# A change to a kernel

A Trainium2 kernel in Tile for eight cores. Each change is traced through the code before it is run; then its result is given, and at the end why.

## The inputs

From the reference program:

~~~python
D_MODEL = 2048
BATCH = 1
SEQ = 512
DEPTH = 1
PLE_DIM = 256
HEAD_DIM = 128
ATTN_HEADS = 8
RET_HEADS = 8
ATTN_WIDTH = ATTN_HEADS * HEAD_DIM
RET_WIDTH = RET_HEADS * HEAD_DIM
MIX_WIDTH = ATTN_WIDTH + RET_WIDTH
IN_COLS = 3 * ATTN_WIDTH + 4 * RET_WIDTH
D_FF = -(-(8 * D_MODEL) // (3 * 256)) * 256
MOBA_BLOCK = 256
MOBA_TOPK = 3
MOBA_Q_CHUNK = 32
RET_CHUNK = 128
ROPE_THETA = 10000.0
RMS_EPS = 1e-6
NEG_INF = -1e30
kernel_name = "hymba_moba_retnet_hybrid_layer"
_drawn_inputs = setup_float32
def setup_float32(seed: int = 0) -> dict:
    key = jax.random.key(0)
    ks = jax.random.split(key, 20)
    f32 = jnp.float32
    nrm = lambda k, shape, fan: jax.random.normal(k, shape, f32) * (fan ** -0.5)
    gain = lambda k, shape: 1.0 + 0.05 * jax.random.normal(k, shape, f32)
    return {
        "x": jax.random.normal(ks[0], (BATCH, SEQ, D_MODEL), f32),
        "p": jax.random.normal(ks[1], (DEPTH, BATCH, SEQ, PLE_DIM), f32),
        "g_mix": gain(ks[2], (DEPTH, D_MODEL)),
        "w_in": nrm(ks[3], (DEPTH, D_MODEL, IN_COLS), D_MODEL),
        "q_norm": gain(ks[4], (DEPTH, HEAD_DIM)),
        "k_norm": gain(ks[5], (DEPTH, HEAD_DIM)),
        "g_ret": gain(ks[6], (DEPTH, RET_WIDTH)),
        "w_o": nrm(ks[7], (DEPTH, MIX_WIDTH, D_MODEL), MIX_WIDTH),
        "g_ffn": gain(ks[8], (DEPTH, D_MODEL)),
        "w_gate": nrm(ks[9], (DEPTH, D_MODEL, D_FF), D_MODEL),
        "w_up": nrm(ks[10], (DEPTH, D_MODEL, D_FF), D_MODEL),
        "w_down": nrm(ks[11], (DEPTH, D_FF, D_MODEL), D_FF),
        "g_ple": gain(ks[12], (DEPTH, D_MODEL)),
        "w_ple_gate": nrm(ks[13], (DEPTH, D_MODEL, D_MODEL), D_MODEL),
        "b_ple_gate": 0.01 * jax.random.normal(ks[14], (DEPTH, D_MODEL), f32),
        "w_ple_proj": nrm(ks[15], (DEPTH, PLE_DIM, D_MODEL), PLE_DIM),
    }
def setup_float32(seed=0):
    import zlib
    import numpy as np
    out = dict(_drawn_inputs(seed))
    spreads = {}
    factors = {'q_norm': 8.0, 'k_norm': 8.0, 'g_ret': 2.746, 'g_ple': 23.881, 'b_ple_gate': 200.0}
    for name, (base, spread) in spreads.items():
        noise = np.random.default_rng([zlib.crc32(name.encode()), seed]).standard_normal(out[name].shape)
        drawn = base * np.exp(spread * noise) if base else spread * noise
        out[name] = __import__('jax').numpy.asarray(drawn.astype(out[name].dtype))
    for name, factor in factors.items():
        out[name] = (out[name] * factor).astype(out[name].dtype)
    return out
def setup_inputs():
    return {k: jnp.asarray(v).astype(jnp.bfloat16) for k, v in setup_float32(0).items()}
~~~

## The kernel

This version passes the check below.

~~~python
import numpy as np
from concourse import bass, mybir
GROUPS = [list(range(8))]
ALL = ("core_a", "core_b", "hbm")
BF = mybir.dt.bfloat16
F32 = mybir.dt.float32
ACT = mybir.ActivationFunctionType
ALU = mybir.AluOpType
AXX = mybir.AxisListType.X
P = 128
NT = 4
EPS = 1e-6
NEG = -1e30
def input_shard_spec():
    return {
        "x": (None, None, ALL),
        "w_in": (None, None, ALL),
        "g_mix": (None, ALL),
        "w_o": (None, None, ALL),
        "w_gate": (None, None, ALL),
        "w_up": (None, None, ALL),
        "w_down": (None, ALL, None),
        "w_ple_gate": (None, None, ALL),
        "w_ple_proj": (None, None, ALL),
        "g_ffn": (None, ALL),
        "g_ple": (None, ALL),
        "b_ple_gate": (None, ALL),
        "g_ret": (None, ALL),
    }
def _rope_tables():
    pos = np.arange(512, dtype=np.float32)
    fa = np.power(np.float32(10000.0), -np.arange(0, 128, 2, dtype=np.float32) / np.float32(128))
    fr = np.power(np.float32(10000.0), -np.linspace(0.0, 1.0, 64, dtype=np.float32))
    out = []
    for f in (fa, fr):
        ang = (pos[:, None] * f[None, :].astype(np.float32)).astype(np.float32)
        out += [np.cos(ang), np.sin(ang)]
    tab = np.stack(out, axis=1).astype(np.float32)
    return np.ascontiguousarray(tab.reshape(NT, P, 4 * 64).transpose(1, 0, 2).reshape(P, -1))
def _consts():
    q = np.arange(P)
    mask = np.where(q[None, :] > q[:, None], np.float32(NEG), np.float32(0.0))
    h = np.arange(8, dtype=np.float32)
    lg = np.log(1.0 - np.power(2.0, -5.0 - h)).astype(np.float32)
    lg = np.broadcast_to(lg, (P, 8)).copy().view(np.uint16).view(mybir.dt.np(BF))
    return np.concatenate([np.concatenate([np.eye(P, dtype=np.float32), mask], axis=1).astype(mybir.dt.np(BF)), lg], axis=1)
def kernel(tc, ins, outs):
    nc = tc.nc
    v, s, pe, sp = nc.vector, nc.scalar, nc.tensor, nc.sync
    out = outs[0][0]
    x = ins["x"][0]
    rope_d = nc.inline_tensor(_rope_tables(), name="rope_tab")
    const_d = nc.inline_tensor(_consts(), name="const_tab")
    from contextlib import ExitStack
    with ExitStack() as es:
        wp = es.enter_context(tc.sbuf_pool(name="weights", bufs=1))
        wsh = es.enter_context(tc.sbuf_pool(name="wshared", bufs=16))
        cp = es.enter_context(tc.sbuf_pool(name="consts", bufs=1))
        w1 = es.enter_context(tc.sbuf_pool(name="work1", bufs=1))
        wk = es.enter_context(tc.sbuf_pool(name="work", bufs=2))
        bg = es.enter_context(tc.sbuf_pool(name="big", bufs=10))
        ps = es.enter_context(tc.psum_pool(name="psum", bufs=8))
        def big(shape, dt=BF):
            return bg.tile(shape, dt, name="big", tag="big")
        def bank(dt=F32):
            return ps.tile([P, 512 if dt == F32 else 1024], dt, name="bank", tag="bank")
        order = [[("x", 0), ("x", 1), ("z", 0), ("z", 1), ("x", 2), ("mix", 0)], [("z", 2), ("x1", 0), ("mix", 1)], [("x1", 1), ("z", 3), ("mix", 2)],
                 [("rs", 0)], [("x1", 2), ("x2", 0), ("mix", 3)], [("rs", 1)], [("x1", 3), ("o", 0), ("x2", 1)], [("rs", 2)],
                 [("o", 1), ("x2", 2)], [("aa", 0), ("aa", 1), ("xh", 0), ("xh", 1), ("st", 3), ("o", 2), ("o", 3)]]
        opened = {}
        def open_next():
            if not order or order[0][0][0] == "rs":
                return
            dsts = [[big([P, 8, {"o": 256, "mix": 256, "aa": 128, "z": 128, "xh": 128, "st": 1}.get(kind, 258)], F32 if kind in ("z", "st") else BF)
                     for _ in range(2 if (kind, t) == ("x", 2) else 1)] for kind, t in order[0]]
            cm = tc.collective(replica_groups=GROUPS, shared_outs=[d_[:] for dst in dsts for d_ in dst], sems=len(dsts))
            cc = cm.__enter__()
            for key, dst, sem in zip(order[0], dsts, cc.sems):
                opened[key] = [cm, cc, dst, sem, 0]
        def send(kind, t, *srcs):
            e = opened[kind, t]
            how = {"rearrange": "R p S f -> S p R f"} if kind in ("aa", "z") else {"repeat": "R p f -> S p R f"}
            e[4] = sum(e[1].remote_dma_broadcast_einops(d_[:], src, remote_sem=e[3], **how) for d_, src in zip(e[2], srcs))
        def recv(kind, t):
            cm, cc, dst, sem, inc = opened.pop((kind, t))
            cc.wait_inc(sem, inc, acquire=[d_[:] for d_ in dst])
            if not opened:
                cm.__exit__(None, None, None)
                order.pop(0)
                open_next()
            return dst if len(dst) > 1 else dst[0]
        def gather(kind, t, src):
            send(kind, t, src)
            return recv(kind, t)
        def reduce_scatter(t, dst, src):
            assert order.pop(0) == [("rs", t)]
            with tc.collective(replica_groups=GROUPS, shared_outs=[dst], shared_ins=[src], sems=1) as cc:
                (recv,) = cc.sems
                inc = cc.remote_dma_broadcast_einops(dst, src, remote_sem=recv, reduce="R p S n -> S p n", op=ALU.add)
                cc.wait_inc(recv, inc, acquire=[dst], acquire_for_writing=[src])
            open_next()
        xown = cp.tile([P, NT, 256], BF, name="xown")
        sp.dma_start(out=xown[:], in_=x.rearrange("(t p) c -> p t c", p=P))
        cst = cp.tile([P, 272], BF, name="cst")
        s.dma_start(out=cst[:], in_=const_d[:, :])
        gv = cp.tile([8, P], BF, name="gv")
        gvm = cp.tile([2, P], BF, name="gvm")
        sp.dma_start(out=gvm[:], in_=ins["g_mix"][0].rearrange("(k p) -> k p", p=P))
        warm_in = cp.tile([P, 1], F32, name="warm_in")
        v.memset(warm_in[:], 0.0)
        s.activation(warm_in[:], warm_in[:], ACT.Square)
        qkg = cp.tile([P, 2, P], BF, name="qkg")
        bple = cp.tile([P, 256], BF, name="bple")
        win = [wsh.tile([P, 7, P], BF, name="wsh", tag="wsh") for k in range(16)]
        wv = ins["w_in"][0].rearrange("(k p) (s c) -> k p s c", p=P, s=7)
        paced, win_dma = [], []
        SYNC = mybir.DependencyInfo(mybir.DependencyClass.Sync, mybir.DependencyReason.DATA)
        def load(dst, src, depth=5):
            i = sp.dma_start(out=dst, in_=src)
            i = getattr(i, "ins", i)
            if len(paced) >= depth:
                tc.add_manual_dep(i, paced[-depth].name, SYNC, reason="pace the bulk loads")
            paced.append(i)
            return i
        for k in range(16):
            win_dma.append(load(win[k][:], wv[k], 3 if k < 6 else 4))
            if k == 10:
                for r, n in enumerate(("g_ffn", "g_ple")):
                    sp.dma_start(out=gv[2 * r : 2 * r + 2, :], in_=ins[n][0].rearrange("(k p) -> k p", p=P))
                sp.dma_start(out=gv[4:5, :], in_=ins["g_ret"][:, :])
        rope = cp.tile([P, NT, 2, 2, 64], F32, name="rope")
        rope2 = rope[:].rearrange("p t a b f -> p (t a b f)")
        apid, vpid = s.partition_id(), v.partition_id()
        asend = {j: ((apid * 7 + j) & 7) * P for j in range(7)}
        vsend = {j: ((vpid * 7 + j) & 7) * P for j in (3, 4, 5, 6, 7)}
        arecv = {i: ((((apid + (i + 1)) >> 3) + i) & 7) * P for i in range(7)}
        vrecv = {i: ((((vpid + (i + 1)) >> 3) + i) & 7) * P for i in range(2)}
        wo = [wp.tile([P, 4, 256], BF, name=f"wo{i}") for i in range(4)]
        wgu = [wp.tile([P, 2, 704], BF, name=f"wgu{k}") for k in range(16)]
        decay = cp.tile([P, NT, P], F32, name="decay")
        def load_mid():
            i = load(rope2[:, 0:256], rope_d[:, 0:256], 4)
            tc.add_manual_dep(i, last_copy[0].name, SYNC, reason="these loads behind the first exchange of heads")
            sp.dma_start(out=qkg[:, 0, :], in_=ins["q_norm"][0].partition_broadcast(P))
            sp.dma_start(out=qkg[:, 1, :], in_=ins["k_norm"][0].partition_broadcast(P))
            wov = ins["w_o"][0].rearrange("(k p) c -> p k c", p=P)
            for i in range(4):
                load(wo[i][:], wov[:, 4 * i : 4 * i + 4, :], 4)
                if i == 1:
                    load(rope2[:, 256:512], rope_d[:, 256:512], 4)
            for a, n in enumerate(("w_gate", "w_up")):
                if a == 1:
                    load(rope2[:, 512:768], rope_d[:, 512:768])
                for k in range(16):
                    load(wgu[k][:, a, :], ins[n][0][k * P : (k + 1) * P, :], 4 + a)
            load(rope2[:, 768:1024], rope_d[:, 768:1024])
        wtl = [wp.tile([P, P], BF, name=f"wtl{k}") for k in range(16)]
        def build_tail(a):
            for k in range(16):
                nc.gpsimd.tensor_copy(wtl[k][:, 64 * a : 64 * a + 64], wgu[k][:, a, 640:704])
        rel = decay
        def build_rel():
            nc.gpsimd.iota(rel[:], [[-P, NT], [1, P]], base=P * (NT - 1), channel_multiplier=-1, allow_small_or_imprecise_dtypes=True)
            nc.gpsimd.affine_select(rel[:, NT - 1, :], rel[:, NT - 1, :], [[1, P]], ALU.is_ge, 1e6, base=0, channel_multiplier=-1)
        def build_decay():
            lg = cp.tile([P, 2], F32, name="lg")
            v.memset(lg[:, 1:2], -0.5 * float(np.log(128.0)))
            s.copy(lg[:, 0:1], cst[:, 256:272].bitcast(F32)[:, bass.ds(apid, 1)])
            s.activation(decay[:].rearrange("p a c -> p (a c)"), rel[:].rearrange("p a c -> p (a c)"), ACT.Exp, bias=lg[:, 1:2], scale=lg[:, 0:1])
        wd = {}
        wd5 = [wp.tile([P, 1024], BF, name=f"wd5_{g}") for g in range(2)]
        for g in range(2):
            nc.gpsimd.memset(wd5[g][64:128, :], 0.0)
        def load_late():
            for g in range(2):
                for k in range(6):
                    n = P if k < 5 else 64
                    w = wd5[g] if k == 5 else wsh.tile([P, 1024], BF, name="wsh", tag="wsh")
                    wd[k, g] = w
                    load(w[0:n, :], ins["w_down"][0][k * P : k * P + n, g * 1024 : (g + 1) * 1024])
            for i in range(4):
                w = wsh.tile([P, 4, 256], BF, name="wsh", tag="wsh")
                wpg.append(w)
                load(w[:], wpv[:, 4 * i : 4 * i + 4, :])
            load(bple[:], ins["b_ple_gate"][0].partition_broadcast(P))
            load(pin[:], ins["p"][0, 0].rearrange("(t p) c -> p t c", p=P))
            load(wpj[:], ins["w_ple_proj"][0].rearrange("(k p) c -> p k c", p=P))
        pin = cp.tile([P, NT, 256], BF, name="pin")
        wpj = wp.tile([P, 2, 256], BF, name="wpj")
        wpg = []
        wpv = ins["w_ple_gate"][0].rearrange("(k p) c -> p k c", p=P)
        idb = cst[:, 0:P]
        msk = cst[:, P : 2 * P]
        mcol = cp.tile([P, 1], BF, name="mcol")
        v.memset(mcol[:], 1.0 / 2048.0)
        onb = cp.tile([P, P], BF, name="onb")
        v.memset(onb[:], 1.0)
        gT = cp.tile([P, 7], F32, name="gT")
        gmix, gffn, gple, gret = gT[:, 0:2], gT[:, 2:4], gT[:, 4:6], gT[:, 6:7]
        def gains(lo, n, src):
            gp = bank(BF)
            pe.transpose(gp[:, 0:n], src[0:n, :], idb[0:n, 0:n])
            v.tensor_copy(gT[:, lo : lo + n], gp[:, 0:n])
        idf = cp.tile([P, P], F32, name="idf")
        ms = cp.tile([P, NT], F32, name="ms")
        rxs = cp.tile([P, NT], F32, name="rxs")
        rx = [rxs[:, i : i + 1] for i in range(NT)]
        hT = {}
        I32 = mybir.dt.int32
        def rsqrt(o, i, between=()):
            other = list(between)
            def gap():
                if other:
                    other.pop(0)()
            n = i.shape[1]
            h = wk.tile([P, 4], F32, name="nwh")
            y = wk.tile([P, 4], F32, name="nwy")
            y2 = wk.tile([P, 4], F32, name="nwz")
            hh, yy, zz = h[:, 0:n], y[:, 0:n], y2[:, 0:n]
            v.tensor_scalar(hh, i, EPS, -0.5, ALU.add, ALU.mult)
            gap()
            v.tensor_scalar(yy.bitcast(I32), hh.bitcast(I32), 1, -1, ALU.logical_shift_right, ALU.bitwise_xor)
            gap()
            v.tensor_scalar(yy.bitcast(I32), yy.bitcast(I32), float(0x9EF759E0), None, ALU.add)
            gap()
            for it in range(2):
                for c in range(n):
                    cc = slice(c, c + 1)
                    v.scalar_tensor_tensor(y2[:, cc], y[:, cc], h[:, cc], y[:, cc], ALU.mult, ALU.mult)
                gap()
                v.scalar_tensor_tensor(o if it == 1 else yy, zz, 1.5, yy, ALU.add, ALU.mult)
                if it == 0:
                    gap()
            while other:
                gap()
        def stage_x(t, after=None):
            pay = w1.tile([P, 258], BF, name=f"pay0_{t}")
            jk = wk.tile([P, 256], BF, name="jk0")
            tp = bank(BF)
            for b in range(2):
                pe.transpose(tp[:, b * P : (b + 1) * P], xown[:, t, b * P : (b + 1) * P], idb)
            if t == 0:
                gains(0, 2, gvm)
            s.activation(jk[:], xown[:, t, :], ACT.Square, scale=2048.0**-0.5, accum_out=ms[:, t : t + 1])
            for b in range(2):
                v.tensor_scalar(pay[:, b * P : (b + 1) * P], tp[:, b * P : (b + 1) * P], gmix[:, b : b + 1], None, ALU.mult)
            e = nc.gpsimd if after is not None else v
            i = e.tensor_copy(pay[:, 256:257], ms[:, t : t + 1])
            if after is not None:
                tc.add_manual_dep(getattr(i, "ins", i), after.name, SYNC, reason="this exchange behind the loads that come first")
            e.tensor_tensor(pay[:, 257:258], ms[:, t : t + 1], pay[:, 256:257], ALU.subtract)
            return pay
        def stat_x(m, t):
            for i in range(2):
                v.tensor_reduce(m[:, i : i + 1], hT[t + i][:, :, 256:258], mybir.AxisListType.XY, ALU.add)
        zall, zpay, last_copy = {}, {}, {}
        def own_slot(pf, start, j):
            at = pf[:, bass.ds(start, P)]
            return bass.AP(tensor=at.tensor, offset=at.offset, ap=[list(d) for d in at.ap], runtime_checks=at.runtime_checks,
                           dep_tracking_offset=pf[:, j * P : (j + 1) * P].offset)
        def stage_a(t):
            za, zb = bank(), bank()
            pay = big([P, 8, P], F32)
            zpay[t] = pay
            pf = pay[:].rearrange("p a b -> p (a b)")
            v.memset(own_slot(pf, vsend[7], 7), 0.0)
            for k in range(16):
                st, sp_ = k == 0, k == 15
                hk = hT[t][:, k // 2, (k % 2) * P : (k % 2 + 1) * P]
                pe.matmul(za[:, 0:512], hk, win[k][:, 0:4, :], start=st, stop=sp_)
                pe.matmul(zb[:, 0:384], hk, win[k][:, 4:7, :], start=st, stop=sp_)
                yield
            for j in (4, 0, 5, 1, 6, 2, 3):
                src = za[:, j * P : (j + 1) * P] if j < 4 else zb[:, (j - 4) * P : (j - 3) * P]
                if t == 0 and j > 2:
                    i = v.tensor_scalar(own_slot(pf, vsend[j], j), src, rx[t], None, ALU.mult)
                    last_copy[0] = getattr(i, "ins", i)
                else:
                    s.activation(own_slot(pf, asend[j], j), src, ACT.Copy, scale=rx[t])
            yield
            if t:
                send("z", t, pay[:])
            zall[t] = recv("z", t)
        qkT = [cp.tile([P, 4, P], BF, name=f"qkT{t}") for t in range(NT)]
        vv = [cp.tile([P, 2, P], BF, name=f"vv{t}") for t in range(NT)]
        mixall = {}
        def stage_b(t):
            z = zall[t][:].rearrange("p a b -> p (a b)")
            n = t + 1
            def sec(i, where=arecv):
                return z[:, bass.ds(where[i], P)]
            m2 = wk.tile([P, 2], F32, name="m2")
            jk = wk.tile([P, 2, P], BF, name="jk")
            za_s = w1.tile([P, 2, P], F32, name="za_s")
            za_r = w1.tile([P, 2, P], F32, name="za_r")
            ma_, mr_ = [w1.tile([P, 2, 2, 64], F32, name=f"mb{kind}") for kind in range(2)]
            zr_s = w1.tile([P, 2, P], F32, name="zr_s")
            for h in range(2):
                s.activation(jk[:, h, :], sec(h), ACT.Square, scale=128.0**-0.5, accum_out=m2[:, h : h + 1])
            s.copy(zr_s[:, 0, :], sec(3))
            s.copy(zr_s[:, 1, :], sec(4))
            s.copy(vv[t][:, 1, :], sec(5))
            s.copy(vv[t][:, 0, :], sec(2))
            zg = wk.tile([P, P], F32, name="zg")
            s.activation(zg[:], sec(6), ACT.Copy, scale=0.5)
            sl = wk.tile([P, P], F32, name="sl")
            s.activation(sl[:], zg[:], ACT.Tanh)
            qk = wk.tile([P, 4, P], BF, name="qk")
            def rope_steps(kind, z_, m_, dst, e):
                z4 = z_[:].rearrange("p h (a f) -> p (h a) f", a=2)
                m4 = m_[:].rearrange("p h a f -> p (h a) f")
                zz = z_[:].rearrange("p h (a f) -> p h a f", a=2)
                dd = dst.rearrange("p h (a f) -> p h a f", a=2)
                cos, sin = [rope[:, t, kind, i, :].unsqueeze(1).to_broadcast([P, 4, 64]) for i in range(2)]
                return [lambda: e.tensor_tensor(m4, z4, sin, ALU.mult), lambda: e.tensor_tensor(z4, z4, cos, ALU.mult),
                        lambda: e.tensor_tensor(dd[:, :, 0, :], zz[:, :, 0, :], m_[:, :, 1, :], ALU.subtract),
                        lambda: e.tensor_tensor(dd[:, :, 1, :], zz[:, :, 1, :], m_[:, :, 0, :], ALU.add)]
            steps = rope_steps(1, zr_s, mr_, qk[:, 2:4, :], nc.gpsimd)
            for step in steps[:3]:
                step()
            yield
            sqk = wk.tile([P, 2], F32, name="sqk")
            for h in range(2):
                v.tensor_tensor(za_s[:, h, :], sec(h, vrecv), qkg[:, h, :], ALU.mult)
            rsqrt(sqk[:], m2[:], rope_steps(0, za_s, ma_, za_r[:], v))
            for h in range(2):
                v.tensor_scalar(qk[:, h, :], za_r[:, h, :], sqk[:, h : h + 1], None, ALU.mult)
            rope_steps(1, zr_s, mr_, qk[:, 2:4, :], v)[3]()
            yield
            tp = bank(BF)
            for h in range(4):
                pe.transpose(tp[:, h * P : (h + 1) * P], qk[:, h, :], idb)
            v.tensor_copy(qkT[t][:].rearrange("p a b -> p (a b)"), tp[:, 0:512])
            yield
            R = bank()
            for j in range(n):
                pe.matmul(R[:, j * P : (j + 1) * P], qkT[j][:, 3, :], qkT[t][:, 2, :], start=True, stop=True)
            S = bank()
            for j in range(n):
                pe.matmul(S[:, j * P : (j + 1) * P], qkT[t][:, 0, :], qkT[j][:, 1, :], start=True, stop=j < t)
            pe.matmul(S[:, t * P : n * P], idb, msk, start=False, stop=True)
            nm = wk.tile([P, 2], F32, name="nm")
            v.tensor_reduce(nm[:, 0:1], S[:, 0 : n * P], AXX, ALU.max, negate=True)
            v.tensor_scalar(nm[:, 1:2], nm[:, 0:1], 128.0**-0.5, None, ALU.mult)
            pf = w1.tile([P, 512], F32, name="pf")
            l = wk.tile([P, 2], F32, name="l")
            s.activation(pf[:, 0 : n * P], S[:, 0 : n * P], ACT.Exp, bias=nm[:, 1:2],
                         scale=128.0**-0.5, accum_out=l[:, 0:1])
            pr = wk.tile([P, 512], BF, name="pr")
            v.tensor_tensor(pr[:, 0 : n * P], R[:, 0 : n * P],
                            decay[:, NT - n :, :].rearrange("p a b -> p (a b)"), ALU.mult)
            yield
            rr = bank()
            for j in range(n):
                pe.matmul(rr[:, 0:P], pr[:, j * P : (j + 1) * P], vv[j][:, 1, :], start=j == 0, stop=j == t)
            mr = wk.tile([P, 4], F32, name="mr")
            s.activation(jk[:, 0, :], rr[:, 0:P], ACT.Square, scale=128.0**-0.5, accum_out=mr[:, 0:1])
            v.reciprocal(l[:, 1:2], l[:, 0:1])
            pb = wk.tile([P, 512], BF, name="pb")
            v.tensor_scalar(pb[:, 0 : n * P], pf[:, 0 : n * P], l[:, 1:2], None, ALU.mult)
            yield
            pt = bank(BF)
            for j in range(n):
                pe.transpose(pt[:, j * P : (j + 1) * P], pb[:, j * P : (j + 1) * P], idb)
            pts = wk.tile([P, 512], BF, name="pts")
            s.copy(pts[:, 0 : n * P], pt[:, 0 : n * P])
            v.scalar_tensor_tensor(sl[:], sl[:], 1.0, zg[:], ALU.add, ALU.mult)
            rm = mr[:, 3:4]
            rsqrt(rm, mr[:, 0:1])
            ro = wk.tile([P, P], BF, name="ro")
            v.scalar_tensor_tensor(ro[:], rr[:, 0:P], rm, sl[:], ALU.mult, ALU.mult)
            yield
            aT = bank()
            for j in range(n):
                pe.matmul(aT[:, 0:P], vv[j][:, 0, :], pts[:, j * P : (j + 1) * P], start=j == 0, stop=j == t)
            rT = bank(BF)
            pe.transpose(rT[:, 0:P], ro[:], idb)
            mix = wk.tile([P, 2, P], BF, name="mix")
            v.tensor_copy(mix[:, 0, :], aT[:, 0:P])
            v.tensor_scalar(mix[:, 1, :], rT[:, 0:P], gret, None, ALU.mult)
            send("mix", t, mix[:].rearrange("p a b -> p (a b)"))
            yield
            mixall[t] = recv("mix", t)
        def stat_rows(t, sq, pay):
            st = bank()
            for b in range(2):
                pe.matmul(st[:, 0:1], sq[:, b, :], mcol[:], start=b == 0, stop=b == 1)
            v.tensor_copy(pay[:, 256:257], st[:, 0:1])
            v.tensor_tensor(pay[:, 257:258], st[:, 0:1], pay[:, 256:257], ALU.subtract)
        def token_scale(recv, name):
            m = wk.tile([P, 2], F32, name=name + "m")
            mh = wk.tile([P, 1], F32, name=name + "h")
            ml = wk.tile([P, 1], F32, name=name + "l")
            mb16 = wk.tile([P, 1], BF, name=name + "b")
            v.tensor_reduce(m[:, 0:1], recv[:, :, 256:258], mybir.AxisListType.XY, ALU.add)
            rsqrt(m[:, 1:2], m[:, 0:1])
            v.tensor_copy(mb16[:], m[:, 1:2])
            v.tensor_copy(mh[:], mb16[:])
            v.tensor_tensor(ml[:], m[:, 1:2], mh[:], ALU.subtract)
            dg = wk.tile([P, 2, P], BF, name=name + "g")
            v.tensor_scalar(dg[:, 0, :], idb, mh[:], None, ALU.mult)
            v.tensor_scalar(dg[:, 1, :], idb, ml[:], None, ALU.mult)
            def spread():
                rb = bank()
                for i in range(2):
                    pe.matmul(rb[:, 0:P], onb[:], dg[:, i, :], start=i == 0, stop=i == 1)
                o = wk.tile([P, P], F32, name=name + "d")
                v.tensor_copy(o[:], rb[:, 0:P])
                return o
            return spread
        x1o, x1all, rb2s, x2o, x2all = {}, {}, {}, {}, {}
        def stage_c(t):
            pay = wk.tile([P, 258], BF, name="pay2")
            sq = wk.tile([P, 2, P], BF, name="sq")
            xo = cp.tile([P, 256], F32, name=f"x1o{t}")
            x1o[t] = xo
            xcs = []
            for b in range(2):
                xc = bank()
                xcs.append(xc)
                cs = slice(b * P, (b + 1) * P)
                pe.matmul(xc[:, 0:P], xown[:, t, cs], idb, start=True, stop=False)
                for h in range(2):
                    for R in range(8):
                        k = h * 8 + R
                        pe.matmul(xc[:, 0:P], wo[k // 4][:, k % 4, cs], mixall[t][:, R, h * P : (h + 1) * P],
                                  start=False, stop=k == 15)
                s.activation(sq[:, b, :], xc[:, 0:P], ACT.Square)
                v.tensor_scalar(pay[:, cs], xc[:, 0:P], gffn[:, b : b + 1], None, ALU.mult)
                yield
            for b in range(2):
                s.copy(xo[:, b * P : (b + 1) * P], xcs[b][:, 0:P])
            yield
            stat_rows(t, sq, pay)
            x1all[t] = gather("x1", t, pay[:])
        hTs = [cp.tile([P, 6, P], BF, name=f"ffh{i}") for i in range(2)]
        for i in range(2):
            nc.gpsimd.memset(hTs[i][64:128, 5, :], 0.0)
        def stage_f(t):
            xa = x1all[t]
            G, Z = bank(), bank()
            def blocks(dst, j, w):
                for k in range(16):
                    pe.matmul(dst[:, j * P : (j + 1) * P], w(k),
                              xa[:, k // 2, (k % 2) * P : (k % 2 + 1) * P], start=k == 0, stop=k == 15)
            for j in range(4):
                blocks(G, j, lambda k: wgu[k][:, 0, j * P : (j + 1) * P])
                if j == 1:
                    spread = token_scale(xa, "rs1")
                if j == 3:
                    rs = spread()
                yield
            blocks(Z, 0, lambda k: wgu[k][:, 0, 512:640])
            rb2 = wk.tile([P, P], F32, name="rb2")
            v.scalar_tensor_tensor(rb2[:], rs[:], 0.5, rs[:], ALU.mult, ALU.mult)
            rb2s[t] = rb2
            h = hTs[t % 2]
            gs = w1.tile([P, 6, P], F32, name="gs")
            gf = gs[:].rearrange("p a b -> p (a b)")
            v.tensor_tensor(gs[:, 0:4, :], G[:].rearrange("p (a b) -> p a b", a=4), rs[:].unsqueeze(1).to_broadcast([P, 4, P]), ALU.mult)
            s.activation(gf[:, 0:512], gf[:, 0:512], ACT.Tanh, scale=0.5)
            yield
            blocks(Z, 1, lambda k: wgu[k][:, 1, 512:640])
            v.scalar_tensor_tensor(gf[:, 0:512], gf[:, 0:512], 1.0, G[:], ALU.add, ALU.mult)
            if t == NT - 1:
                v.tensor_tensor(gs[:, 0:4, :], gs[:, 0:4, :], rb2[:].unsqueeze(1).to_broadcast([P, 4, P]), ALU.mult)
            v.tensor_tensor(gs[:, 4, :], Z[:, 0:P], rs[:], ALU.mult)
            s.activation(gf[:, 512:640], gf[:, 512:640], ACT.Tanh, scale=0.5)
            yield
            for j in range(4):
                U = bank()
                blocks(U, 0, lambda k: wgu[k][:, 1, j * P : (j + 1) * P])
                if j == 0:
                    v.scalar_tensor_tensor(gf[:, 512:640], gf[:, 512:640], 1.0, Z[:, 0:P], ALU.add, ALU.mult)
                    if t == NT - 1:
                        v.tensor_tensor(gs[:, 4, :], gs[:, 4, :], rb2[:], ALU.mult)
                    v.tensor_tensor(h[:, 4, :], gf[:, 512:640], Z[:, P : 2 * P], ALU.mult)
                v.tensor_tensor(h[:, j, :], gf[:, j * P : (j + 1) * P], U[:, 0:P], ALU.mult)
                if j == 2:
                    v.scalar_tensor_tensor(gf[0:64, 640:768], gf[0:64, 640:768], 1.0, Z2[0:64, 0:P], ALU.add, ALU.mult)
                    if t == NT - 1:
                        v.tensor_tensor(gs[0:64, 5, :], gs[0:64, 5, :], rb2[0:64, :], ALU.mult)
                    v.tensor_tensor(h[0:64, 5, :], gf[0:64, 640:768], Z2[64:128, 0:P], ALU.mult)
                yield
                if j == 1:
                    Z2 = bank()
                    blocks(Z2, 0, lambda k: wtl[k][:])
                    v.tensor_tensor(gs[0:64, 5, :], Z2[0:64, 0:P], rs[0:64, :], ALU.mult)
                    s.activation(gf[0:64, 640:768], gf[0:64, 640:768], ACT.Tanh, scale=0.5)
                    yield
            last = t == NT - 1
            pay = [big([P, 8, P]) for g in range(2)] if last else big([P, 2048])
            for g in range(4):
                dns = [bank(), bank()] if last else [bank()] * 2
                for j in range(4):
                    dn = dns[j // 2]
                    c = 8 * (g % 2) + 2 * j + g // 2 if last else g * 4 + j
                    for i, k in enumerate((4, 0, 1, 5, 2, 3)):
                        pe.matmul(dn[:, j * P : (j + 1) * P], wd[k, c // 8][:, (c % 8) * P : (c % 8 + 1) * P], h[:, k, :],
                                  start=i == 0, stop=i == 5)
                if last:
                    dst = pay[g // 2][:, 4 * (g % 2) : 4 * (g % 2) + 4, :].rearrange("p a b -> p (a b)")
                    v.tensor_copy(dst[:, 0:256], dns[0][:, 0:256])
                    s.copy(dst[:, 256:512], dns[1][:, 256:512])
                    if g % 2:
                        rsd[t, g // 2] = gather("aa", g // 2, pay[g // 2][:])
                else:
                    if g % 2:
                        v.tensor_copy(pay[:, g * 512 : (g + 1) * 512], dn[:])
                    else:
                        s.copy(pay[:, g * 512 : (g + 1) * 512], dn[:])
                    if g == 3:
                        r = wk.tile([P, 256], BF, name="rsd")
                        reduce_scatter(t, r[:], pay[:].rearrange("p (s n) -> p s n", s=8))
                        rsd[t] = r
                yield
        rsd = {}
        def stage_d(t):
            x2 = x1o[t]
            tm = wk.tile([P, 256], F32, name="tm")
            v.tensor_tensor(tm[:].rearrange("p (a b) -> p a b", a=2), rsd[t][:].rearrange("p (a b) -> p a b", a=2),
                            rb2s[t][:].unsqueeze(1).to_broadcast([P, 2, P]), ALU.mult)
            v.tensor_tensor(x2[:], x2[:], tm[:], ALU.add)
            x2o[t] = x2
            pay = wk.tile([P, 258], BF, name="pay4")
            sq = wk.tile([P, 2, P], BF, name="sq4")
            s.activation(sq[:].rearrange("p a b -> p (a b)"), x2[:], ACT.Square)
            v.tensor_tensor(pay[:, 0:256].rearrange("p (a b) -> p a b", a=2), x2[:].rearrange("p (a b) -> p a b", a=2),
                            gple.unsqueeze(2).to_broadcast([P, 2, P]), ALU.mult)
            yield
            stat_rows(t, sq, pay)
            x2all[t] = gather("x2", t, pay[:])
        def stage_d_last():
            t = NT - 1
            x2 = x1o[t]
            x2o[t] = x2
            sq = wk.tile([P, 2, P], BF, name="sq4")
            x2all[t] = []
            for b in range(2):
                pay = w1.tile([P, 128], BF, name=f"pay5_{b}")
                cs = slice(b * P, (b + 1) * P)
                acc = bank()
                for R in range(8):
                    pe.matmul(acc[:, 0:P], idb, rsd[t, b][:, R, :], start=R == 0, stop=R == 7)
                v.tensor_tensor(x2[:, cs], x2[:, cs], acc[:, 0:P], ALU.add)
                s.activation(sq[:, b, :], x2[:, cs], ACT.Square)
                v.tensor_scalar(pay[:, 0:P], x2[:, cs], gple[:, b : b + 1], None, ALU.mult)
                send("xh", b, pay[:])
                yield
                if b == 1:
                    st = bank()
                    for i in range(2):
                        pe.matmul(st[:, 0:1], sq[:, i, :], mcol[:], start=i == 0, stop=i == 1)
                    ms3 = w1.tile([P, 1], F32, name="ms3")
                    v.tensor_copy(ms3[:], st[:, 0:1])
                    send("st", t, ms3[:])
                x2all[t].append(recv("xh", b))
                yield
        def warm(n, src):
            w = bank()
            for _ in range(n):
                pe.matmul(w[:], idb, src, start=True, stop=True)
        proj = cp.tile([P, NT, 256], F32, name="proj")
        def stage_p(t):
            tp = bank(BF)
            for b in range(2):
                pe.transpose(tp[:, b * P : (b + 1) * P], pin[:, t, b * P : (b + 1) * P], idb)
            pT = wk.tile([P, 2, P], BF, name="pT")
            v.tensor_copy(pT[:].rearrange("p a b -> p (a b)"), tp[:, 0:256])
            yield
            pj = bank()
            for k in range(2):
                pe.matmul(pj[:, 0:256], pT[:, k, :], wpj[:, k, :], start=k == 0, stop=k == 1)
            v.tensor_scalar(proj[:, t, :], pj[:, 0:256], 0.5, None, ALU.mult)
        def stage_e(t):
            xa = x2all[t]
            m = wk.tile([P, 2], F32, name="me")
            v.tensor_reduce(m[:, 0:1], xa[:, :, 256:258], mybir.AxisListType.XY, ALU.add)
            rsqrt(m[:, 1:2], m[:, 0:1])
            yield
            xt = bank()
            for b in range(2):
                pe.transpose(xt[:, b * P : (b + 1) * P], x2o[t][:, b * P : (b + 1) * P], idf[:])
            pg = bank()
            for k in range(16):
                pe.matmul(pg[:, 0:256], xa[:, k // 2, (k % 2) * P : (k % 2 + 1) * P], wpg[k // 4][:, k % 4, :],
                          start=k == 0, stop=k == 15)
                if t == 2 and k == 9:
                    yield
            yield
            pre = wk.tile([P, 256], F32, name="pre")
            v.scalar_tensor_tensor(pre[:], pg[:, 0:256], m[:, 1:2], bple[:], ALU.mult, ALU.add)
            s.activation(pre[:], pre[:], ACT.Tanh, scale=0.5)
            v.scalar_tensor_tensor(pre[:], pre[:], 1.0, proj[:, t, :], ALU.add, ALU.mult)
            po = wk.tile([P, 256], BF, name="po")
            v.tensor_tensor(po[:], pre[:], xt[:, 0:256], ALU.add)
            oa = gather("o", t, po[:])
            if t < 2:
                store(t, oa)
            else:
                late[t] = oa
        late = {}
        def store(t, oa):
            return sp.dma_start(out=out[t * P : (t + 1) * P, :], in_=oa[:].rearrange("p r f -> p (r f)"))
        def stage_e_last():
            t = NT - 1
            xt = bank()
            for b in range(2):
                pe.transpose(xt[:, b * P : (b + 1) * P], x2o[t][:, b * P : (b + 1) * P], idf[:])
            xs = wk.tile([P, 256], F32, name="xs")
            s.copy(xs[:], xt[:, 0:256])
            pg = [bank(), bank()]
            pre = wk.tile([P, 256], F32, name="pre")
            po = wk.tile([P, 256], BF, name="po")
            m = wk.tile([P, 2], F32, name="me")
            yield
            def gate(b, c):
                for R in range(8):
                    k = 2 * R + b
                    pe.matmul(pg[c][:, 0:P], x2all[t][b][:, R, 0:P], wpg[k // 4][:, k % 4, c * P : (c + 1) * P],
                              start=b == 0 and R == 0, stop=b == 1 and R == 7)
            gate(0, 0)
            gate(0, 1)
            yield
            gate(1, 0)
            gate(1, 1)
            v.tensor_reduce(m[:, 0:1], recv("st", t)[:], mybir.AxisListType.XY, ALU.add)
            rsqrt(m[:, 1:2], m[:, 0:1])
            for c in range(2):
                cs = slice(c * P, (c + 1) * P)
                v.scalar_tensor_tensor(pre[:, cs], pg[c][:, 0:P], m[:, 1:2], bple[:, cs], ALU.mult, ALU.add)
                s.activation(pre[:, cs], pre[:, cs], ACT.Tanh, scale=0.5)
            for c in range(2):
                cs = slice(c * P, (c + 1) * P)
                v.scalar_tensor_tensor(pre[:, cs], pre[:, cs], 1.0, proj[:, t, cs], ALU.add, ALU.mult)
            for c in range(2):
                cs = slice(c * P, (c + 1) * P)
                i = v.tensor_tensor(po[:, cs], pre[:, cs], xs[:, cs], ALU.add)
            oa = gather("o", t, po[:])
            j = store(2, late[2])
            tc.add_manual_dep(getattr(j, "ins", j), getattr(i, "ins", i).name, SYNC, reason="this store behind the last exchange")
            store(t, oa)
        def run(g, n=1):
            for _ in range(n):
                next(g, None)
        with tc.manual_schedule(engines={mybir.EngineType.PE, mybir.EngineType.DVE, mybir.EngineType.Activation, mybir.EngineType.Pool, mybir.EngineType.SP}):
            c = [stage_c(t) for t in range(NT)]
            d = [stage_d(t) for t in range(NT)]
            e = [stage_e(t) for t in range(NT)]
            f = [stage_f(t) for t in range(NT)]
            open_next()
            b = [stage_b(t) for t in range(NT)]
            d[NT - 1] = stage_d_last()
            pays = {0: stage_x(0)}
            send("x", 0, pays[0][:])
            pays[1] = stage_x(1)
            send("x", 1, pays[1][:])
            hT[0], hT[1] = recv("x", 0), recv("x", 1)
            pays[2], pays[3] = stage_x(2, win_dma[11]), stage_x(3, win_dma[11])
            send("x", 2, pays[2][:], pays[3][:])
            warm(6, xown[:, 0:2, :])
            build_rel()
            v.tensor_copy(idf[:], idb)
            mx = wk.tile([P, 2], F32, name="mx")
            stat_x(mx, 0)
            rsqrt(rxs[:, 0:2], mx[:])
            build_decay()
            a = [stage_a(t) for t in range(NT)]
            run(a[0], 4)
            for n in (2, 2, 2, 3, 3):
                run(a[0], n)
                run(a[1])
            run(a[0])
            load_mid()
            send("z", 0, zpay[0][:])
            hT[2], hT[3] = recv("x", 2)
            mx2 = wk.tile([P, 2], F32, name="mx")
            stat_x(mx2, 2)
            rsqrt(rxs[:, 2:4], mx2[:])
            run(a[0])
            run(a[1], 3)
            gains(2, 5, gv)
            run(a[1], 8)
            run(b[0], 2)
            run(a[1])
            run(a[2], 5)
            run(b[0])
            run(a[1])
            run(a[2], 1)
            run(b[0])
            run(a[2], 2)
            run(b[0])
            run(a[2], 2)
            run(b[0])
            run(a[2], 3)
            run(b[0])
            run(b[1], 2)
            run(a[2], 3)
            run(b[0])
            run(a[2])
            run(a[3], 3)
            run(c[0], 3)
            run(a[3])
            run(c[0])
            run(b[1])
            run(a[2])
            run(a[3], 2)
            run(b[1])
            run(a[3], 3)
            run(b[1])
            run(a[3], 1)
            run(b[1])
            run(a[3], 1)
            load_late()
            p_ = [stage_p(t) for t in range(NT)]
            def weave(g, plan):
                for i in range(15):
                    run(g)
                    for x_ in plan.get(i, ()):
                        x_() if callable(x_) else run(x_)
            B1, B2, B3 = b[1], b[2], b[3]
            C1, C2, C3 = c[1], c[2], c[3]
            D0, D1, D2, D3 = d
            E0, E1, E2, E3 = e
            A3 = a[3]
            weave(f[0], {0: [B1, A3, A3, A3], 1: [A3, A3, A3, B1, B2, B2], 2: [lambda: build_tail(0), C1, C1, C1], 3: [C1], 4: [A3, lambda: build_tail(1), B2],
                         6: [B2], 9: [B2], 11: [B2], 13: [B2, B2]})
            weave(f[1], {0: [B3], 1: [B3], 3: [C2, C2, C2], 4: [C2, B3], 6: [B3], 8: [p_[0]], 9: [B3], 10: [p_[0]], 11: [B3], 12: [D0], 13: [D0, B3, B3]})
            weave(f[2], {0: [E0], 1: [E0], 2: [E0], 3: [C3, C3, C3], 4: [C3], 7: [p_[1]], 8: [p_[1]],
                         11: [D1, p_[2]], 12: [D1, p_[2]], 13: [p_[3]], 14: [p_[3]]})
            weave(f[3], {0: [E1], 1: [E1], 2: [E1], 4: [D2], 6: [D2], 12: [E2]})
            E3 = stage_e_last()
            run(D3)
            run(E2)
            run(D3)
            run(D3)
            run(E2)
            run(D3)
            run(E3)
            run(E3)
            run(E2)
            run(D3)
            run(E3)
~~~

## The check

Each version is built for the chip and then run in the instruction-level simulator with its race detector on. The run must end, and the outputs must be finite and agree with the reference within bounds. A version can fail by a data race, a semaphore race, a deadlock, NaN or inf, wrong values, a read of memory that it has not written, or a refusal by the build. The simulator fills memory that was never written with NaN and refuses most reads of bytes that still belong to an earlier tile. Tile gives a tile its slot at its first write; tiles of one tag take their slots in the order in which the code first writes them, while other ready work may be reordered; a deadlock over slots is found when the kernel is built.

## Change 1, to the kernel above

~~~diff
--- before.py
+++ after.py
@@ -100,7 +100,9 @@
                 cc.wait_inc(recv, inc, acquire=[dst], acquire_for_writing=[src])
             open_next()
         xown = cp.tile([P, NT, 256], BF, name="xown")
-        sp.dma_start(out=xown[:], in_=x.rearrange("(t p) c -> p t c", p=P))
+        xv = x.rearrange("(t p) c -> p t c", p=P)
+        sp.dma_start(out=xown[:, 0, :], in_=xv[:, 0, :])
+        sp.dma_start(out=xown[:, 1:4, :], in_=xv[:, 1:4, :])
         cst = cp.tile([P, 272], BF, name="cst")
         s.dma_start(out=cst[:], in_=const_d[:, :])
         gv = cp.tile([8, P], BF, name="gv")
@@ -241,18 +243,18 @@
                 pe.transpose(tp[:, b * P : (b + 1) * P], xown[:, t, b * P : (b + 1) * P], idb)
             if t == 0:
                 gains(0, 2, gvm)
-            s.activation(jk[:], xown[:, t, :], ACT.Square, scale=2048.0**-0.5, accum_out=ms[:, t : t + 1])
+            stat = pay[:, 256:258].bitcast(F32)
+            own = stat if after is None else ms[:, t : t + 1]
+            s.activation(jk[:], xown[:, t, :], ACT.Square, scale=2048.0**-0.5, accum_out=own)
             for b in range(2):
                 v.tensor_scalar(pay[:, b * P : (b + 1) * P], tp[:, b * P : (b + 1) * P], gmix[:, b : b + 1], None, ALU.mult)
-            e = nc.gpsimd if after is not None else v
-            i = e.tensor_copy(pay[:, 256:257], ms[:, t : t + 1])
             if after is not None:
+                i = nc.gpsimd.tensor_copy(stat, own)
                 tc.add_manual_dep(getattr(i, "ins", i), after.name, SYNC, reason="this exchange behind the loads that come first")
-            e.tensor_tensor(pay[:, 257:258], ms[:, t : t + 1], pay[:, 256:257], ALU.subtract)
             return pay
         def stat_x(m, t):
             for i in range(2):
-                v.tensor_reduce(m[:, i : i + 1], hT[t + i][:, :, 256:258], mybir.AxisListType.XY, ALU.add)
+                v.tensor_reduce(m[:, i : i + 1], hT[t + i][:, :, 256:258].bitcast(F32), mybir.AxisListType.XY, ALU.add)
         zall, zpay, last_copy = {}, {}, {}
         def own_slot(pf, start, j):
             at = pf[:, bass.ds(start, P)]
@@ -385,14 +387,13 @@
             st = bank()
             for b in range(2):
                 pe.matmul(st[:, 0:1], sq[:, b, :], mcol[:], start=b == 0, stop=b == 1)
-            v.tensor_copy(pay[:, 256:257], st[:, 0:1])
-            v.tensor_tensor(pay[:, 257:258], st[:, 0:1], pay[:, 256:257], ALU.subtract)
+            v.tensor_copy(pay[:, 256:258].bitcast(F32), st[:, 0:1])
         def token_scale(recv, name):
             m = wk.tile([P, 2], F32, name=name + "m")
             mh = wk.tile([P, 1], F32, name=name + "h")
             ml = wk.tile([P, 1], F32, name=name + "l")
             mb16 = wk.tile([P, 1], BF, name=name + "b")
-            v.tensor_reduce(m[:, 0:1], recv[:, :, 256:258], mybir.AxisListType.XY, ALU.add)
+            v.tensor_reduce(m[:, 0:1], recv[:, :, 256:258].bitcast(F32), mybir.AxisListType.XY, ALU.add)
             rsqrt(m[:, 1:2], m[:, 0:1])
             v.tensor_copy(mb16[:], m[:, 1:2])
             v.tensor_copy(mh[:], mb16[:])
@@ -575,7 +576,7 @@
         def stage_e(t):
             xa = x2all[t]
             m = wk.tile([P, 2], F32, name="me")
-            v.tensor_reduce(m[:, 0:1], xa[:, :, 256:258], mybir.AxisListType.XY, ALU.add)
+            v.tensor_reduce(m[:, 0:1], xa[:, :, 256:258].bitcast(F32), mybir.AxisListType.XY, ALU.add)
             rsqrt(m[:, 1:2], m[:, 0:1])
             yield
             xt = bank()
@@ -666,8 +667,9 @@
             rsqrt(rxs[:, 0:2], mx[:])
             build_decay()
             a = [stage_a(t) for t in range(NT)]
-            run(a[0], 4)
-            for n in (2, 2, 2, 3, 3):
+            run(a[0], 5)
+            run(a[1], 2)
+            for n in (2, 2, 2, 2, 3):
                 run(a[0], n)
                 run(a[1])
             run(a[0])
@@ -680,10 +682,10 @@
             run(a[0])
             run(a[1], 3)
             gains(2, 5, gv)
-            run(a[1], 8)
+            run(a[1], 6)
             run(b[0], 2)
             run(a[1])
-            run(a[2], 5)
+            run(a[2], 7)
             run(b[0])
             run(a[1])
             run(a[2], 1)
@@ -695,10 +697,10 @@
             run(a[2], 3)
             run(b[0])
             run(b[1], 2)
-            run(a[2], 3)
+            run(a[2], 1)
             run(b[0])
             run(a[2])
-            run(a[3], 3)
+            run(a[3], 5)
             run(c[0], 3)
             run(a[3])
             run(c[0])
@@ -723,11 +725,12 @@
             D0, D1, D2, D3 = d
             E0, E1, E2, E3 = e
             A3 = a[3]
-            weave(f[0], {0: [B1, A3, A3, A3], 1: [A3, A3, A3, B1, B2, B2], 2: [lambda: build_tail(0), C1, C1, C1], 3: [C1], 4: [A3, lambda: build_tail(1), B2],
-                         6: [B2], 9: [B2], 11: [B2], 13: [B2, B2]})
-            weave(f[1], {0: [B3], 1: [B3], 3: [C2, C2, C2], 4: [C2, B3], 6: [B3], 8: [p_[0]], 9: [B3], 10: [p_[0]], 11: [B3], 12: [D0], 13: [D0, B3, B3]})
-            weave(f[2], {0: [E0], 1: [E0], 2: [E0], 3: [C3, C3, C3], 4: [C3], 7: [p_[1]], 8: [p_[1]],
-                         11: [D1, p_[2]], 12: [D1, p_[2]], 13: [p_[3]], 14: [p_[3]]})
+            F1 = f[1]
+            weave(f[0], {0: [B1, A3, A3], 1: [A3, A3, B1, B2, B2], 2: [lambda: build_tail(0), C1, C1, C1], 3: [C1], 4: [A3, lambda: build_tail(1), B2],
+                         6: [B2], 10: [B2], 11: [B2], 12: [B3, F1], 13: [B2, B2, F1]})
+            weave(f[1], {0: [B3], 1: [C2, C2, C2], 2: [C2, B3], 4: [B3], 5: [D0], 7: [D0], 8: [B3], 9: [B3, p_[0]], 10: [p_[0]], 11: [B3, B3]})
+            weave(f[2], {0: [E0], 1: [E0], 2: [E0], 3: [C3, C3, C3], 4: [C3], 6: [p_[1]], 7: [D1], 8: [p_[1]], 9: [D1],
+                         11: [p_[2]], 12: [p_[2]], 13: [p_[3]], 14: [p_[3]]})
             weave(f[3], {0: [E1], 1: [E1], 2: [E1], 4: [D2], 6: [D2], 12: [E2]})
             E3 = stage_e_last()
             run(D3)
~~~

### Trace

1. The diff, hunk by hunk.
   - `xown` is loaded by two DMAs, `[:, 0, :]` and `[:, 1:4, :]`, instead of one.
   - `stage_x`: columns 256:258 of `pay` become one fp32. For t = 0, 1 it is the `accum_out` of the Square; for t = 2, 3 it is copied by Pool from `ms`.
   - `stat_x`, `token_scale` and `stage_e` reduce the same columns through `.bitcast(F32)`; `stat_rows` writes fp32 there.
   - The run counts of `a[0..3]` move.
   - The `weave` plans move, with two runs of `f[1]` and one of `B3` inside `f[0]`.

2. Split load. The pieces cover index 0 and 1..3 of NT = 4, so all of `xown` is written. Readers are `stage_x` (slice t), `warm(6, xown[:, 0:2, :])`, which touches both pieces, and `stage_c`. Does `warm` run before the second DMA? Tile derives a wait from each overlapping write, and both writes precede it in code. Closed.

3. The fp32 word. The start is 256 x 2 = 512 bytes into `pay`, a multiple of 4, which meets the operand alignment of the Trainium skill's SBUF page. The `pay` row is 516 bytes, or 129 words. In a received tile `[P, 8, 258]` the row step of 258 bf16 becomes 129 fp32, the count 2 becomes 1, and the partition row is 2064 bf16 = 1032 words. All divide evenly. `tensor_reduce` over XY then sees `[P, 8, 1]` and yields `[P, 1]` in fp32.

4. Who writes both halves before the send?
   - t = 0, 1: `accum_out=own` with `own = stat`, four bytes by ACT, while DVE writes columns 0:256. These are disjoint bytes, and both come before `send`.
   - t = 2, 3: ACT writes `ms[:, t]`, Pool executes `tensor_copy(stat, own)` and carries the manual dependency on `win_dma[11]`. The exchange still waits behind that load. Pool touches only SBUF.
   - `stat_rows`: DVE reads fp32 PSUM and writes fp32 SBUF, legal.
   - Columns 0 and 1 of `ms` are now unwritten; its only reader is `own` for t = 2, 3. Closed.

5. Do any bf16 readers still see these bits? Matmuls read `(k % 2) * P` up to 256 at most, and no `idb` multiply reaches 256:258. Every 256:258 reader of `x`, `x1` and `x2` is converted; `xh` is 128 wide and `st` was already fp32. The exchange is `repeat` with equal dtypes and no `reduce`, so it copies bytes. The low half may look like a bf16 NaN, but nothing computes on it as bf16. The table in `_consts` sends fp32 bits through bf16 the same way, though with only eight values. Sum of squares was hi + lo before; now it is exact fp32, so the value is no worse.

6. Run counts of `stage_a`, which takes 18 runs: 16 matmul runs, then copies, then exchange.
   - `a[0]`: 5 + 2+2+2+2+3 = 16, then 17 is the copies before `send("z", 0, ...)`, then 18.
   - `a[1]`: 2 + 5 = 7, +3 = 10, +6 = 16, then 17 and 18.
   - `a[2]`: 7+1+2+2+3 = 15, +1 = 16, then 17 and 18.
   - `a[3]`: 5, 6, 8, 11, 12, 13; plan 0 gives 15, plan 1 gives 17, plan 4 gives 18.
   Each total lands on the copies and exchange at the old place. First writes of `zpay` and of the `za`, `zb` banks keep their order.

7. Weave of `f[0]`. `stage_f` has 15 yields: indices 0–3 G, 4 Z0, 5 Z1, 6–7 U, 8 Z2, 9–10 U, 11–14 the down blocks. `F1` at 12 and 13 runs G0 and G1 of tile 1 and `token_scale`. `x1all[1]` exists since `C1` ran 3 times at index 2 and once at 3. `B3` at 12 needs `zall[3]`, received at 4. `B2` runs 2 at index 1, then 4, 6, 10, 11, and 2 at 13: eight, with send then recv of `mix` 2. The group closes before index 14, so `assert order.pop(0) == [("rs", t)]` holds for t = 0.

8. Weave of `f[1]`, already two runs ahead: index i runs step i+2. `reduce_scatter(1)` therefore falls at index 12. Is the group x1 2, x2 0, mix 3 closed by then? `C2`: three at 1, one at 2. `D0`: 5 and 7. `B3`: 1 earlier, then 0, 2, 4, 8, 9, and two at 11, totalling 8. All end by index 11. Index 13 resumes an ended generator, and `next(g, None)` absorbs it.

9. Weave of `f[2]`. Its group is x1 3, o 0, x2 1: `E0` at 0–2, `C3` ends at 4, `D1` at 7 and 9. `E0` needs `proj[0]`, from `p_[0]` at 9 and 10 of `f[1]`. `p_[1]` ends at 8, before `E1`. Rs 2 at index 14 finds its entry at the head.

10. Slots. Early `F1` holds one bank, G, from index 12 of `f[0]` until step 5 of `f[1]`. Beside it at index 13: `aT`, `rT`, one `dn`. In `f[1]` at indices 1–2: G, two `xc`, `rb`, then Z, `st` and `tp`, with releases between; at most eight. Could `gs` (one slot) collide? The first write for tile 1 is at step 4, after `f[0]` ended. `rs1*` and `rb2` have two slots: `rb2` of tile 2 comes at index 4 of `f[2]`, after `D0`. `zr_s` and `mr_` of `B3` follow `B2`'s run 2; `sl` and `zg` have two slots.

11. The `big` tag. Groups open at the same events, and each `pay` comes in the same order between them. In `f[1]` live: x1 1, mix 2, z 3, x1 2, x2 0, mix 3, pay, which is 7 of 10. No cycle appears.

12. Weighing. The riskiest new access is the fp32 word sent through bf16 tiles; the matching `.bitcast(F32)` in every reader closes it, and the matmul slices stop at 256. The second risk is `F1` ahead of its weave, closed by the recv of x1 1 at index 3 and the rs asserts at 14 and 12. No fault was found, so a pass is forecast.

Verdict before the run: it passes the check (chance of passing: 88 in 100).

### Result

The version produced NaN or inf.

~~~text
concourse.bass_interp.WorkerFailure: Worker process crashed during simulation: 1 (exit code 1), 5 (exit code 1), 6 (exit code 1), 8 (exit code 1)
Worker 1 raised bass_rust.NonfiniteError: pay0_0_244 has 1 nan elements, 0.0030281007751937986%
(The other workers' errors are in this exception's `raised`, and on stderr.)
~~~

## Trying a fix

The percentage belongs to `pay0_0_244`: one NaN in 33024 elements, 128 x 258, so the whole `pay0_0` was examined as bf16. Only the `send` of `pays[0][:]` names that range. The change lets `accum_out=own` put one fp32 in columns 256:258. Its low 16 bits are arbitrary; exponent bits all ones with a nonzero mantissa read as a bf16 NaN, in about 1 word in 256. Step 5 saw this and dismissed it, but the exchange itself reads bf16. Four workers met it; their other messages are not printed. The exchange needs a view in which every element is finite. As fp32, each word's upper half is a finite bf16, or is the fp32 statistic itself. Mending `send` and the receive tiles also covers `x1` and `x2`, where `stat_rows` has the same slip.

~~~diff
--- before.py
+++ after.py
@@ -72,5 +72,5 @@
             if not order or order[0][0][0] == "rs":
                 return
-            dsts = [[big([P, 8, {"o": 256, "mix": 256, "aa": 128, "z": 128, "xh": 128, "st": 1}.get(kind, 258)], F32 if kind in ("z", "st") else BF)
+            dsts = [[big([P, 8, {"o": 256, "mix": 256, "aa": 128, "z": 128, "xh": 128, "st": 1}.get(kind, 129)], BF if kind in ("o", "mix", "aa", "xh") else F32)
                      for _ in range(2 if (kind, t) == ("x", 2) else 1)] for kind, t in order[0]]
             cm = tc.collective(replica_groups=GROUPS, shared_outs=[d_[:] for dst in dsts for d_ in dst], sems=len(dsts))
@@ -80,4 +80,6 @@
         def send(kind, t, *srcs):
             e = opened[kind, t]
+            if kind in ("x", "x1", "x2"):
+                srcs = [src.bitcast(F32) for src in srcs]
             how = {"rearrange": "R p S f -> S p R f"} if kind in ("aa", "z") else {"repeat": "R p f -> S p R f"}
             e[4] = sum(e[1].remote_dma_broadcast_einops(d_[:], src, remote_sem=e[3], **how) for d_, src in zip(e[2], srcs))
@@ -89,4 +91,6 @@
                 order.pop(0)
                 open_next()
+            if kind in ("x", "x1", "x2"):
+                dst = [d_[:].bitcast(BF) for d_ in dst]
             return dst if len(dst) > 1 else dst[0]
         def gather(kind, t, src):
~~~

Both ends of `x`, `x1` and `x2` now move 129 fp32 words per row, the same 516 bytes, so slot sizes and counts stay. Matmuls slice the bf16 view below column 256, and the reduces take the word as fp32. The new risks are the bitcast of a whole received tile down to bf16, a DMA through a bitcast source, and an ordering fault hidden by the early stop. The traced schedule makes the last one unlikely. Chance of passing: 82 in 100.

The patched version passed the check.

The run confirms that an fp32 view at `send`, with fp32 receive tiles, passes; `pay` itself is still declared bf16. It tests none of the three hunks alone, and the patched version was not run on a chip. The patch only quiets the check: the same bytes move in the same order. It gives up nothing. "Four workers met it" is a guess: four crashed, but only worker 1's NaN is shown.

## Why change 1 failed

The rule that decides is the check's own: it fails on NaN or inf, and a transfer is judged by the dtype with which it reads, even where no engine computes on the values. The passing run bears this out, since `pay` kept its bf16 declaration and only the view in `send` changed on the source side. Before the change, the hi + lo pair in columns 256 and 257 was two true bf16 numbers. On a chip the push would copy these bytes and every reader bitcasts to F32, so only the checker objects.

The trace in hindsight. Step 5 reached the place and closed it wrongly: "The low half may look like a bf16 NaN, but nothing computes on it as bf16." It assumed that only arithmetic is checked for NaN, although the check names NaN or inf without that limit. It leaned on `_consts`, whose `lg` carries only eight fixed values that need not hit a NaN pattern. Estimating 128/256, about half a NaN per tile and core, would have shown that a hit somewhere on eight cores was very likely.

Step 12 repeated the error by naming the bitcast in the readers as what closes the word. That bitcast covers the reduce only, not the transfer. The run counts of steps 6 to 8 recount correctly, and the patched version keeps that schedule and passes. The last sentence of step 8 is one index early: index 13 resumes `f[1]` after its last yield and so ends it, and only index 14 meets an ended generator; this changes nothing.

To carry over. When fp32 bits are packed into a bf16 tile, check every access that still uses the bf16 dtype, transfers included, and estimate how often the low half is a NaN pattern; sending the payload through an F32 view into F32 tiles, with bf16 views for the matmuls, avoids it here.
